# A change to a kernel

A Trainium2 kernel in raw Bass. Each change is traced through the code before it is run; then its result is given, and at the end why.

## The inputs

From the reference program:

~~~python
D_MODEL = 1024
BATCH = 1
SEQ = 256
DEPTH = 2
D_FF = 2816
MLA_HEADS = 4
MLA_Q_LORA = 384
MLA_KV_LORA = 256
MLA_NOPE = 128
MLA_ROPE = 64
MLA_V = 128
MLA_W = MLA_HEADS * MLA_V
MLSTM_HEADS = 4
MLSTM_DH = 128
MLSTM_W = MLSTM_HEADS * MLSTM_DH
MLSTM_CONV = 4
RET_HEADS = 4
RET_DH = 128
RET_W = RET_HEADS * RET_DH
N_BRANCH = 3
Q_BLOCK = 128
CHUNK = 128
ROPE_THETA = 10000.0
NORM_EPS = 1e-5
NEG_INF = -1e30
DN_ALPHA = (2 * DEPTH) ** 0.25
DN_BETA = (8 * DEPTH) ** -0.25
IN_SPLITS = (MLA_Q_LORA, MLA_KV_LORA, MLA_ROPE,
             MLSTM_W, MLSTM_W, MLSTM_W,
             MLSTM_HEADS, MLSTM_HEADS, MLSTM_W,
             RET_W, RET_W, RET_W, RET_W,
             N_BRANCH * D_MODEL)
IN_COLS = sum(IN_SPLITS)
kernel_name = 'hybrid_mla_mlstm_retention_macaron_deepnorm'
~~~

The reference program's inputs, by name, type and shape:

~~~text
x: float32 [1, 256, 1024]
positions: int32 [1, 256]
ffn1_w_gate: float32 [2, 1024, 2816]
ffn1_w_up: float32 [2, 1024, 2816]
ffn1_w_down: float32 [2, 2816, 1024]
ln1_g: float32 [2, 1024]
ln1_b: float32 [2, 1024]
w_in: float32 [2, 1024, 7880]
mla_q_norm_g: float32 [2, 384]
mla_w_uq: float32 [2, 384, 768]
mla_kv_norm_g: float32 [2, 256]
mla_w_ukv: float32 [2, 256, 1024]
mlstm_conv_w: float32 [2, 4, 1024]
mlstm_conv_b: float32 [2, 1024]
mlstm_gate_b: float32 [2, 8]
mlstm_norm_g: float32 [2, 512]
ret_norm_g: float32 [2, 512]
w_br_mla: float32 [2, 512, 1024]
w_br_mlstm: float32 [2, 512, 1024]
w_br_ret: float32 [2, 512, 1024]
gate_b: float32 [2, 3, 1024]
w_out: float32 [2, 1024, 1024]
ln2_g: float32 [2, 1024]
ln2_b: float32 [2, 1024]
ffn2_w_gate: float32 [2, 1024, 2816]
ffn2_w_up: float32 [2, 1024, 2816]
ffn2_w_down: float32 [2, 2816, 1024]
ln3_g: float32 [2, 1024]
ln3_b: float32 [2, 1024]
~~~

## The kernel

This version passes the check below. Parts that the changes do not touch are left out, as marked.

~~~python
from contextlib import ExitStack
import concourse.bass as bass
import numpy as np
from concourse import mybir
F32 = mybir.dt.float32
F32R = mybir.dt.float32r
I32 = mybir.dt.int32
ALU = mybir.AluOpType
ACT = mybir.ActivationFunctionType
AX = mybir.AxisListType
P = 128
DEPTH, SEQ, D_MODEL, D_FF = 2, 256, 1024, 2816
TT = SEQ // P
KC = D_MODEL // P
HEADS, DH = 4, 128
ROPE = 64
Q_LORA, KV_LORA = 384, 256
QC, VC = Q_LORA // P, KV_LORA // P
# ... lines 19 to 21 left out
MLA_SCALE = (DH + ROPE) ** -0.5
# ... lines 23 to 25 left out
FB = 256
NF = D_FF // FB
# ... lines 28 to 34 stand in the diff
MIX_BASE = U_FFN
N_UNITS = DEPTH * U_LAYER
C_MQ, C_MV, C_GATES, C_MO = 704, 1728, 2240, 2248
C_RQ, C_RK, C_RV, C_RG, C_GL = 2760, 3272, 3784, 4296, 4808
PARAM_SIZES = dict(ln_g=24, ln_b=24, q_g=QC, kv_g=VC, conv_w=CONV * 8, conv_b=8, ml_g=4, rt_g=4,
                   gate_b=24, i_b=1, f_b=1)
# ... lines 41 to 83 left out
def build(nc, a):
# ... lines 85 to 96 left out
    def sem(name):
        return ctx.enter_context(nc.semaphore(name))
# ... lines 99 to 101 left out
    cos_r, sin_r, cos_m, sin_m = (tables[:, n, :] for n in range(4))
    r_raw = region(4 * RING * UNIT)
    raw, wlo = place("raw", [P, RING, UNIT], F32, r_raw), place("wlo", [P, RING, UNIT], F32R, r_raw)
# ... lines 105 to 133 left out
    rg = place("rg", [P, HEADS, SEQ], F32, r_u2 + 4096)
# ... lines 135 to 139 left out
    row_i = place("row_i", [HEADS, SEQ], F32, r_rows)
    row_f = place("row_f", [HEADS, SEQ], F32, r_rows + 1024)
# ... lines 142 to 162 left out
    mo = place("mo", [P, HEADS, SEQ], F32, r_b + 8192)
# ... lines 164 to 168 left out
    rq = place("rq", [P, HEADS, SEQ], F32, r_rq)
# ... lines 170 to 175 left out
    ps = ctx.enter_context(nc.psum_tensor("ps", [P, 8, 512], F32))
# ... lines 177 to 179 left out
    def par_col(l, name, n):
        o = PARAM_AT[name] + n
        return par_all[:, l, o:o + 1]
    ident, ones = C("ident"), C("ones")
# ... lines 184 to 189 stand in the diff
    zeros_ready = sem("zeros_ready")
    silu_done, prod_done, hid_hi, hid_lo = sem("silu_done"), sem("prod_done"), sem("hid_hi"), sem("hid_lo")
# ... lines 192 to 205 left out
    rot_copied, rot_parts, rotated = sem("rot_copied"), sem("rot_parts"), sem("rotated")
    conv_pad, conv_copied, conv_tap, qk_silu = sem("conv_pad"), sem("conv_copied"), sem("conv_tap"), sem("qk_silu")
    q_copied, k_copied, v_copied = sem("q_copied"), sem("k_copied"), sem("v_copied")
    k_done = sem("k_done")
    mo_ready, rg_ready = sem("mo_ready"), sem("rg_ready")
# ... lines 211 to 213 left out
    f_pre, f_abs, f_exp, f_log = sem("f_pre"), sem("f_abs"), sem("f_exp"), sem("f_log")
# ... lines 215 to 222 left out
    y_hi, y_lo = sem("y_hi"), sem("y_lo")
    gates_ready, gate_used = sem("gates_ready"), sem("gate_used")
# ... lines 225 to 230 stand in the diff
        return 2 * l + w
    def step_no(l, w, j):
# ... lines 233 to 236 left out
        return nth_ffn(l, w) * (NF - 2) + j
    def tile_no(stage, t):
# ... lines 239 to 246 stand in the diff
    def flat(ap):
        return ap.rearrange("p a b -> p (a b)")
    def halves(ap):
        return ap.rearrange("p (a b) -> p a b", a=2)
# ... lines 251 to 264 stand in the diff
    def _(sp):
        for s, n in ((gates_ready, 1), (branch_added, 1)):
            sp.sem_inc(s, n)
        def load_x(t):
            sp.dma_start(z[:, t, :], a["x"][0, t * P:(t + 1) * P, :]).then_inc(x_loaded[t], 16)
        sp.dma_start(cst[:, 0:2 * P], a["consts"][:, 0:2 * P]).then_inc(square_loaded, 16)
        load_x(0)
        def load(n, src, shape):
            if n >= RING:
                sp.wait_ge(w_used, done_no(n - RING))
            sp.dma_start(raw[:, n % RING, 0:int(np.prod(shape))].rearrange("p (a b) -> p a b", a=shape[0]), src)\
              .then_inc(w_loaded[n % RING], 16)
        def chunks(src):
            return src.rearrange("(k p) n -> p k n", p=P)
        def load_in(l, m, lo, n):
            load(l * U_LAYER + MIX_BASE + m, chunks(a["w_in"][l, :, lo:lo + n]), (KC, n))
# ... lines 281 to 283 left out
        def ffn(l, w):
# ... lines 285 to 290 left out
            if l == w == 0:
                first = raw[:, 0, :].rearrange("p (a b) -> p a b", a=KC)
                src = cols(wg, 0)
                sp.dma_start(first[:, 0:KC // 2, :], src[:, 0:KC // 2, :]).then_inc(half_loaded, 16)
                sp.dma_start(first[:, KC // 2:, :], src[:, KC // 2:, :]).then_inc(w_loaded[0], 16)
# ... lines 296 to 299 left out
            for j in range(1, NF):
                load(base + 3 * j - 1, cols(wg, j), (KC, FB))
                load(base + 3 * j, cols(wu, j), (KC, FB))
                load(base + 3 * j + 1, rows(j - 1), (2, D_MODEL))
            load(base + 3 * NF - 1, rows(NF - 1), (2, D_MODEL))
        def mixer(l):
            m0 = l * U_LAYER + MIX_BASE
            load_half(l, 0, C_MV, 0)
# ... lines 308 to 321 stand in the diff
                    else:
                        load_in(l, m + i, c + 256 * i, 256)
# ... lines 324 to 333 stand in the diff
            ffn(l, 1)
        sp.wait_ge(x_ready, half_no(3 * DEPTH - 1, 1, 1))
        for i, dst in enumerate((g_row, b_row)):
            sp.dma_start(dst[:, :], a["ln_rows"][DEPTH - 1, 2, i, :].partition_broadcast(P)).then_inc(rows_loaded, 16)
        for half in range(2 * TT):
            t, part = half // 2, slice(512 * (half % 2), 512 * (half % 2) + 512)
            sp.wait_ge(out_ready, half + 1)
            sp.dma_start(a["out"][0, t * P:(t + 1) * P, part], z[:, t, part]).then_inc(out_stored, 16)
        sp.wait_ge(out_stored, 2 * TT * 16)
    @block.gpsimd
    def _(pool):
        pool.memset(rows_all[:, :], 0.0).then_inc(zeros_ready, 1)
        pool.wait_ge(w_loaded[2], 16)
# ... lines 347 to 351 left out
        for n in range(4):
# ... lines 353 to 357 left out
            pool.tensor_scalar(turns[:, :], ang[:, :], 1 / TWO_PI, quarter, ALU.mult, ALU.add).then_inc(angle_step, 1)
            pool.wait_ge(angle_step, s0 + 2)
            pool.tensor_scalar(turns[:, :], turns[:, :], ROUND, None, ALU.add).then_inc(angle_step, 1)
# ... lines 361 to 368 left out
            pool.tensor_scalar(ang[:, :], ang[:, :], quarter * TWO_PI, None, ALU.add).then_inc(angle_step, 1)
# ... lines 370 to 374 left out
                               ALU.mult).then_inc(sign_ready, 1)
# ... lines 376 to 382 stand in the diff
            nth = nth_ffn(l, w)
            def tile_silu(t):
# ... lines 385 to 388 left out
                act.activation(silu[:, t * SEQ:(t + 1) * SEQ], ps[:, TILE_BANK[t], 0:SEQ], ACT.Silu).then_inc(tok_silu, 1)
# ... lines 390 to 394 left out
            def silu_of(j):
# ... lines 396 to 400 left out
                act.activation(silu[:, :], gsum[:, :], ACT.Silu).then_inc(silu_done, 1)
# ... lines 402 to 432 left out
        def layer_norm(l, w):
            turn = l * 3 + w
            act.activation(warm[:, :], C("eps", 1), ACT.Sqrt)
            for t in range(TT):
                act.wait_ge(ln_var, tile_no(turn, t))
                act.activation(std[:, t:t + 1], mv[:, t, 1:2], ACT.Sqrt,
                               bias=C("eps", 1, 1)).then_inc(ln_std, 1)
# ... lines 440 to 445 left out
        def mixer(l):
            m0 = l * U_LAYER + MIX_BASE
            def copy(dst, job, lo=0, n=512, func=ACT.Copy, src=slice(0, P)):
                return act.activation(dst, ps[src, BANK[job], lo:lo + n], func)
# ... lines 450 to 455 left out
            def exps(h):
                act.wait_ge(s_negmax, l * 4 + (h + 1))
                for q, (c0, c1) in enumerate(((0, P), (P, 3 * P))):
                    last = act.activation(sc[:, h % 2, c0:c1], sc[:, h % 2, c0:c1], ACT.Exp,
                                          bias=mx[:, h, q:q + 1], accum_out=rowsum[:, h, q:q + 1])
                last.then_inc(s_exp, 1)
            def pt_copy(h):
                act.wait_ge(p_turned, l * 4 + (h + 1))
                copy(pt[:, h % 2, :], f"T{h}", 0, 384).then_inc(p_copied, 1)
            def bc_copy(h):
                act.wait_ge(bc_done, l * 4 + (h + 1))
                copy(bc[:, h % 2, :], f"bc{h}").then_inc(bc_copied, 1)
# ... lines 468 to 470 left out
            def norm_std(n):
                act.wait_ge(h_vars, l * 4 + (n + 1))
                if n:
                    act.wait_ge(h_scaled, l * 4 + n)
                act.activation(ht_rs[:, :], ps[:, BANK[f"{'mr'[n // 2]}_var{n % 2}"], :], ACT.Sqrt,
                               scale=1.0 / DH, bias=C("eps", 1)).then_inc(h_std, 1)
# ... lines 477 to 484 left out
            copy(flat(lat[:, 0:2, :]), "c0").then_inc(lat_copied, 1)
            hi(m0 + 6)
            act.wait_ge(w_used, done_no(m0 + 3))
            copy(flat(lat[:, 2:4, :]), "c1").then_inc(lat_copied, 1)
            hi(m0 + 7)
            act.wait_ge(w_used, done_no(m0 + 4))
            copy(lat[:, 4, :], "c2", 0, SEQ).then_inc(lat_copied, 1)
            for p0 in (0, ROPE):
                copy(rot[p0:p0 + ROPE, 0:SEQ], "c2", SEQ, SEQ, src=slice(0, ROPE))
            for i in range(4):
# ... lines 495 to 500 stand in the diff
            act.activation(lat_rs[:, SEQ:], ps[:, BANK["rms"], SEQ:], ACT.Sqrt, scale=1.0 / KV_LORA,
                           bias=C("eps", 1)).then_inc(lat_std, 1)
            for i in range(4):
# ... lines 504 to 526 stand in the diff
            act.activation(row_t[:, :], row_t[:, :], ACT.Ln, bias=C("one")[0:HEADS, :]).then_inc(f_log, 1)
            act.wait_ge(conv_tap, l * 32 + 32)
# ... lines 529 to 590 stand in the diff
                        for c in range(2):
                            last = act.activation(gate[:, 2 * i + c, :], ps[:, GATE_BANK[i], c * SEQ:(c + 1) * SEQ],
                                                  ACT.Sigmoid, bias=par_col(l, "gate_b", KC * b + 4 * h + 2 * i + c))
# ... lines 594 to 602 stand in the diff
        act.wait_ge(w_loaded[0], 16)
        act.activation(whi[:, 0, UNIT // 2:], raw[:, 0, UNIT // 2:], ACT.Copy).then_inc(w_hi, 1)
        scale_x(0, 1)
        hi(1)
        hi(2)
        for l in range(DEPTH):
# ... lines 609 to 617 left out
    def _(dve):
        def lo(n):
            dve.wait_ge(w_hi, done_no(n))
            dve.tensor_tensor(w_low(n), raw[:, n % RING, 0:size_of(n)], whi[:, n % RING, 0:size_of(n)].bitcast(F32),
                              ALU.subtract).then_inc(w_lo, 1)
# ... lines 623 to 702 left out
        def layer_norm(l, w):
            turn = l * 3 + w
            last_turn = turn == 3 * DEPTH - 1
            def measure(b):
                if b < 3:
                    dve.wait_ge(y_bank, turn * 3 + (b + 1))
                else:
                    dve.wait_ge(w_used, done_no(l * U_LAYER + (U_FFN, MIX_BASE + U_MIX, U_LAYER)[w] - 1))
                dve.bn_stats(stats[:, b // 2, b % 2, :], ps[:, b, :]).then_inc(ln_stats, 1)
            def aggregate(t):
                dve.wait_ge(ln_stats, turn * 4 + (2 * t + 2))
                dve.bn_aggr(mv[:, t, :], flat(stats[:, t, :, :])).then_inc(ln_var, 1)
# ... lines 715 to 718 left out
            def store_rows(t):
# ... lines 720 to 724 left out
                for c in range(2):
                    part = slice(512 * c, 512 * c + 512)
                    dve.wait_ge(rows_scaled, 2 * t + c + 1)
                    dve.scalar_tensor_tensor(out=z[:, t, part], in0=z[:, t, part], scalar=rstd[:, t:t + 1],
                                             in1=b_row[:, part], op0=ALU.mult, op1=ALU.add).then_inc(out_ready, 1)
# ... lines 730 to 758 left out
        def mixer(l):
# ... lines 760 to 762 left out
            def rotate(r, dst, cos, sin, n=2):
                def wide(x):
                    return halves(x[:, :]) if n == 2 else x[:, 0:SEQ]
                factors = [twice(t) if n == 2 else t for t in (cos, sin)]
                dve.wait_ge(sin_ready, 1)
                dve.wait_ge(rot_copied, l * 6 + (r + 1))
                dve.tensor_tensor(wide(rot), wide(rot), factors[0], ALU.mult)
                dve.tensor_tensor(wide(rot_sw), wide(rot_sw), factors[1], ALU.mult).then_inc(rot_parts, 1)
                dve.wait_ge(rot_parts, l * 6 + (r + 1))
                if dst is None:
                    for i in range(2):
                        r_h = slice(ROPE * i, ROPE * i + ROPE)
                        last = dve.tensor_tensor(q_rope[r_h, i::2, :], wide(rot)[r_h], wide(rot_sw)[r_h], ALU.add)
                    last.then_inc(rotated, 1)
                else:
                    dve.tensor_tensor(dst, wide(rot), wide(rot_sw), ALU.add).then_inc(rotated, 1)
            def conv(i):
                dve.wait_ge(conv_copied, l * 4 + (i + 1))
                dve.wait_ge(conv_pad, l + 1)
                for n, tap in enumerate(range(CONV - 1, -1, -1)):
                    for c, j in enumerate((2 * i, 2 * i + 1)):
                        col = par_col(l, "conv_w", 8 * tap + j)
                        shifted = conv_in[:, j, tap:tap + SEQ]
                        if n == 0:
                            dve.tensor_scalar(ml_qk[:, j, :], shifted, col, par_col(l, "conv_b", j),
                                              ALU.mult, ALU.add).then_inc(conv_tap, 1)
                        else:
                            dve.wait_ge(conv_tap, l * 32 + (8 * i + 2 * (n - 1) + c + 1))
                            stt(ml_qk[:, j, :], shifted, col, ALU.mult, ml_qk[:, j, :], ALU.add).then_inc(conv_tap, 1)
            def scores(h):
# ... lines 793 to 795 left out
                stt(sc[:, h % 2, :], ps[:, BANK[f"S{h}"], 0:384], MLA_SCALE, ALU.mult, C("mask"),
                    ALU.add).then_inc(s_masked, 1)
# ... lines 798 to 819 left out
            def args(h):
# ... lines 821 to 828 left out
                stt(sc[:, h % 2, SEQ:384], bc[:, h % 2, P:SEQ], a_col[:, 1, h:h + 1], ALU.subtract,
                    C("pmask", P, SEQ), ALU.add).then_inc(decay_arg, 1)
# ... lines 831 to 847 left out
            def center(n):
                p = n % 2
                dve.wait_ge(h_means, l * 4 + (n + 1))
                stt(ht[:, p, :], ps[:, BANK[f"{'mr'[n // 2]}_mean{p}"], :], -1.0 / DH, ALU.mult, ht[:, p, :],
                    ALU.add).then_inc(h_centred, 1)
                dve.wait_ge(h_centred, l * 4 + (n + 1))
                if n:
                    dve.wait_ge(h_vars, l * 4 + n)
                dve.tensor_tensor(ht_sq[:, :], ht[:, p, :], ht[:, p, :], ALU.mult).then_inc(h_squared, 1)
            def normalise(n):
# ... lines 858 to 866 left out
                dve.wait_ge(mo_ready if n < 2 else rg_ready, l * 2 + (p + 1))
# ... lines 868 to 889 left out
            for t in range(TT):
                dve.tensor_copy(ml_v[:, t, :], ps[:, BANK[f"mv{t}"], :]).then_inc(v_copied, 1)
# ... lines 892 to 915 left out
            conv(1)
# ... lines 917 to 942 stand in the diff
            dve.wait_ge(log_f, l + 1)
            dve.tensor_tensor_scan(row_t[:, :], row_f[:, :], row_m[:, SEQ:], 0.0, ALU.add,
                                   ALU.add).then_inc(g_row_ready, 1)
            dve.wait_ge(g_row_ready, l + 1)
            dve.tensor_tensor(row_i[:, :], row_i[:, :], row_t[:, :], ALU.subtract).then_inc(a_row_ready, 1)
            dve.wait_ge(a_row_ready, l + 1)
            dve.tensor_tensor_scan(row_m[:, 0:SEQ], row_i[:, :], row_i[:, :], 0.0, ALU.max,
# ... lines 950 to 956 stand in the diff
            dve.wait_ge(a_turned, l + 1)
            dve.tensor_copy(flat(a_col[:, :, :]), ps[:, BANK["aT"], 0:TT * HEADS]).then_inc(a_copied, 1)
# ... lines 959 to 1014 stand in the diff
                        dst = merged[:, 4 * h + 2 * c:4 * h + 2 * c + 2, :]
                        if b == 0:
                            stt(dst, halves(ps[:, BRANCH_BANK[c], :]), 1.0 / ALPHA, ALU.mult, part, ALU.mult)\
                                .then_inc(branch_added, 1)
                        else:
                            stt(part, halves(ps[:, BRANCH_BANK[c], :]), 1.0 / ALPHA, ALU.mult, part, ALU.mult)\
                                .then_inc(gate_used, 1)
                    for c in range(2):
                        if b:
                            dst = merged[:, 4 * h + 2 * c:4 * h + 2 * c + 2, :]
                            dve.wait_ge(gate_used, l * 8 + (4 * b + 2 * h + c - 3))
                            dve.wait_ge(branch_added, turn * 4 + (2 * h + c - 2))
                            dve.tensor_tensor(dst, dst, gate[:, 2 * c:2 * c + 2, :], ALU.add).then_inc(branch_added, 1)
                    if b == 2:
                        for i in (2 * h, 2 * h + 1):
                            part = slice(2 * i, 2 * i + 2)
                            dve.wait_ge(branch_added, turn * 4 + (i + 2))
                            dve.tensor_copy(mhi[:, part, :], merged[:, part, :]).then_inc(m_hi, 1)
# ... lines 1033 to 1042 stand in the diff
                          ALU.subtract).then_inc(half_lo, 1)
        dve.wait_ge(x_upper, 1)
        split_x(0, 0, 1)
        dve.wait_ge(w_hi, 1)
        dve.tensor_tensor(w_low(0)[:, UNIT // 2:], raw[:, 0, UNIT // 2:], whi[:, 0, UNIT // 2:].bitcast(F32),
                          ALU.subtract).then_inc(w_lo, 1)
# ... lines 1049 to 1063 left out
    def _(pe):
# ... lines 1065 to 1090 left out
        def features(out, n, width, cols, xh, xl, n_k):
            wh, wl = slot(n, width)
            for kk in range(n_k):
                last = tile3(out, wh[:, kk, cols], wl[:, kk, cols], xh(kk), xl(kk), kk == 0, kk == n_k - 1)
            return last
        def x_h(kk):
            return xhi[:, kk, :]
        def x_l(kk):
            return xlo[:, kk, :]
        def two_chunks(bank, n, width=256, n_k=KC, xh=x_h, xl=x_l):
# ... lines 1101 to 1146 left out
        def ffn(l, w):
# ... lines 1148 to 1150 left out
            def tile_gate(t):
                for half in range(2):
                    pe.wait_ge(x_upper if half else x_lower, tile_no(stage, t))
                    seed(t, half)
                    if stage or half:
                        pe.wait_ge(w_lo, done_no(base))
# ... lines 1157 to 1162 left out
            def tile_up(t):
                pe.wait_ge(w_lo, done_no(base + 1))
# ... lines 1165 to 1175 left out
            for j in range(1, NF):
                gate, up, down = base + 3 * j - 1, base + 3 * j, base + 3 * j + 1
                pe.wait_ge(w_lo, done_no(gate))
# ... lines 1179 to 1184 left out
                pe.wait_ge(w_lo, done_no(up))
# ... lines 1186 to 1202 left out
                pe.wait_ge(w_lo, done_no(down))
# ... lines 1204 to 1208 left out
            pe.wait_ge(w_lo, done_no(down + 1))
            pe.wait_ge(hid_lo, step_no(l, w, NF - 1))
            last_rows(down + 1, (pick, chunks_of(hhi_last, hlo_last)), stage + 1)
        def mixer(l):
            m0 = l * U_LAYER + MIX_BASE
            stage = l * 3 + 1
            def project(m, job):
                pe.wait_ge(w_lo, done_no(m0 + m))
                two_chunks(BANK[job], m0 + m).then_inc(w_used, 1)
            def values_half(m, jobs, half):
                pe.wait_ge(w_lo, done_no(m0 + m))
                for t, job in enumerate(jobs):
                    for kk in range(KC // 2):
                        last = tile_columns(ps[:, BANK[job], :], m0 + m, kk, half * KC // 2 + kk, t,
                                            half == kk == 0, half == 1 and kk == KC // 2 - 1)
                last.then_inc(w_used, 1)
# ... lines 1225 to 1259 left out
            def ret_scores(h):
                key_scores(f"rS{h}", rq, rk, h).then_inc(rt_scored, 1)
# ... lines 1262 to 1278 left out
            def first_values(t, half):
                pe.wait_ge(w_lo, done_no(m0 + half))
# ... lines 1281 to 1290 left out
            project(2, "c0")
# ... lines 1292 to 1299 stand in the diff
            pe.wait_ge(lat_squared, l * 3 + 3)
            for c in range(QC):
                pe.matmul(ps[:, BANK["rms"], 0:SEQ], ones, lat_sq[:, c, :], start=c == 0, stop=c == QC - 1)
            for c in range(QC, QC + VC):
                last = pe.matmul(ps[:, BANK["rms"], SEQ:], ones, lat_sq[:, c, :], start=c == QC,
                                 stop=c == QC + VC - 1)
            last.then_inc(lat_summed, 1)
            pe.wait_ge(lat_copied, l * 3 + 1)
# ... lines 1308 to 1314 stand in the diff
            for i in range(2):
                k = m0 + 9 + i
                pe.wait_ge(w_lo, done_no(k))
# ... lines 1318 to 1326 left out
            pe.wait_ge(w_lo, done_no(k))
# ... lines 1328 to 1337 left out
            for t in range(TT):
                if t == 0:
                    pe.wait_ge(rot_copied, l * 6 + 2)
                else:
                    pe.wait_ge(q_copied, l * 2 + 2)
                tok = slice(t * P, (t + 1) * P)
                for kk in range(VC):
# ... lines 1345 to 1366 stand in the diff
            mla_scores(2)
# ... lines 1368 to 1371 left out
            for t in range(TT):
# ... lines 1373 to 1379 stand in the diff
            mla_turn(3)
            pe.wait_ge(floor_ready, l + 1)
            pe.wait_ge(s_masked, l * 4 + 4)
# ... lines 1383 to 1390 stand in the diff
            pe.wait_ge(p_copied, l * 4 + 4)
            ml_scores(0)
# ... lines 1393 to 1399 stand in the diff
            ml_values(1)
# ... lines 1401 to 1414 stand in the diff
            ml_values(2)
            pe.wait_ge(ml_probs, l * 4 + 3)
            ml_values(3)
            pe.wait_ge(rotated, l * 6 + 6)
            pe.wait_ge(ml_probs, l * 4 + 4)
            ret_scores(0)
# ... lines 1421 to 1446 stand in the diff
                            pe.wait_ge(mo_ready, l * 2 + i + 1)
                        two_chunks(GATE_BANK[i], k).then_inc(w_used, 1)
# ... lines 1449 to 1453 left out
                            means(3)
# ... lines 1455 to 1461 stand in the diff
                    elif h:
                        pe.wait_ge(branch_added, turn * 4 + 3)
                    else:
                        pe.wait_ge(branch_added, turn * 4 + 1)
                        pe.wait_ge(rg_ready, l * 2 + 2)
                        pe.wait_ge(y_lo, l * 6 + (2 * b + 2))
                    for c in range(4):
                        last = features(ps[:, BRANCH_BANK[c // 2], (c % 2) * SEQ:(c % 2 + 1) * SEQ], k, 512,
                                        slice(c * P, (c + 1) * P), lambda kk: yhi[:, b, kk, :],
                                        lambda kk: ylo[:, b, kk, :], HEADS)
                    last.then_inc(w_used, 1)
            def merged_chunks(i):
                def pick(kk, t):
# ... lines 1475 to 1481 stand in the diff
                    for t in range(TT):
                        seed(t, 0)
                        seed(t, 1)
                if i < MIX_OUT - 1:
                    last = tile_rows(k, 0, merged_chunks(i))
                if i < MIX_OUT - 2:
# ... lines 1488 to 1497 left out
def lay_out(inputs):
# ... lines 1499 to 1502 left out
    uq = np.asarray(inputs["mla_w_uq"]).reshape(DEPTH, Q_LORA, 2, 2, DH + ROPE)
    a["mla_w_uq"] = np.concatenate([uq[..., :DH].reshape(DEPTH, Q_LORA, 2, 2 * DH),
                                    uq[..., DH:].reshape(DEPTH, Q_LORA, 2, 2 * ROPE)], axis=3)\
        .reshape(DEPTH, Q_LORA, -1)
    ln = [[np.asarray(inputs[f"ln{i}_{c}"]) for c in "gb"] for i in (1, 2, 3)]
# ... lines 1508 to 1516 stand in the diff
        ln_g=columns(np.concatenate([g for g, _ in ln], axis=1)),
        ln_b=columns(np.concatenate([b for _, b in ln], axis=1)),
        q_g=columns(inputs["mla_q_norm_g"]), kv_g=columns(inputs["mla_kv_norm_g"]),
        conv_w=columns(np.asarray(inputs["mlstm_conv_w"]).reshape(DEPTH, -1)),
# ... lines 1521 to 1527 stand in the diff
    return {n: np.ascontiguousarray(v) for n, v in a.items()}
# ... lines 1529 to 1539 left out
~~~

## The check

Each version is built for the chip and then run in the instruction-level simulator with its race detector on. The run must end, and the outputs must be finite and agree with the reference within bounds. A version can fail by a data race, a semaphore race, a deadlock, NaN or inf, wrong values, a read of memory that it has not written, or a refusal by the build. The simulator fills memory that was never written with NaN and refuses most reads of bytes that still belong to an earlier tile. The race detector takes semaphore waits and drains, with what follows from them, as order. Queue order serves between TensorE's matmuls and transposes, except in the row-tile case below; on another engine it does not order a compute instruction's write after an earlier compute instruction's read, whatever the distance. It also counts as data races, when nothing orders them, two engines on one PSUM bank and 32-partition quadrant, reads included; two matmuls from different row tiles of one tiling mode into one bank and quadrant; and two Pool instructions in which different Q7 cores both read or both write the same 16 partitions, the cores being counted from each operand's start partition. A wait on an engine's compute instruction covers its earlier compute instructions. Most reads of SBUF or PSUM bytes last written under another tensor's name are refused, padding included.

## Change 1, to the kernel above

~~~diff
--- before.py
+++ after.py
@@ -28,7 +28,8 @@
 UNIT = 2048
 RING = 5
 U_FFN = 3 * NF
-MIX_FIXED, MIX_LOOP, MIX_OUT = 23, 18, 4
+MIX_FIXED, MIX_LOOP, MIX_OUT = 22, 18, 4
+C2 = 228
 U_MIX = MIX_FIXED + MIX_LOOP + MIX_OUT
 U_LAYER = 2 * U_FFN + U_MIX
 FFN_BASE = (0, U_FFN + U_MIX)
@@ -184,6 +185,7 @@
     square_loaded, const_loaded = sem("square_loaded"), sem("const_loaded")
     x_loaded, out_stored = [sem(f"x_loaded{t}") for t in range(TT)], sem("out_stored")
     w_loaded = [sem(f"w_loaded{s}") for s in range(RING)]
+    c2_loaded = sem("c2_loaded")
     w_hi, w_lo, w_used = sem("w_hi"), sem("w_lo"), sem("w_used")
     angle_step, sin_ready, sign_ready = sem("angle_step"), sem("sin_ready"), sem("sign_ready")
     half_loaded, half_hi, half_lo = sem("half_loaded"), sem("half_hi"), sem("half_lo")
@@ -225,6 +227,9 @@
     branch_added, m_hi, m_lo = sem("branch_added"), sem("m_hi"), sem("m_lo")
     def done_no(n):
         return n + 1
+    def load_no(n):
+        own = [l * U_LAYER + MIX_BASE + 4 for l in range(DEPTH)]
+        return n // RING + 1 - sum(c <= n and c % RING == n % RING for c in own)
     def w_low(n):
         return wlo[:, n % RING, 0:size_of(n)]
     def nth_ffn(l, w):
@@ -239,8 +244,8 @@
         return stage * TT + t + 1
     def half_no(stage, t, half):
         return (stage * TT + t) * 2 + half + 1
-    MIX_SIZE = ([2048] * 4 + [KC * 192] + [2048] * 4 + [QC * 384] * 2 + [VC * 1024]
-                + [KC * 2 * HEADS] + [2048] * (MIX_FIXED - 13 + MIX_LOOP + MIX_OUT))
+    MIX_SIZE = ([2048] * 4 + [KC * C2] + [2048] * 4 + [QC * 384] * 2 + [VC * 1024]
+                + [2048] * (MIX_FIXED - 12 + MIX_LOOP + MIX_OUT))
     def size_of(n):
         k = n % U_LAYER - MIX_BASE
         return MIX_SIZE[k] if 0 <= k < U_MIX else UNIT
@@ -251,14 +256,14 @@
     def twice(table):
         return table.unsqueeze(1).broadcast_to([P, 2, SEQ])
     PROJ = ["c0", "c1", "c2", "qk0", "qk1", "qk2", "qk3", "qn0", "qr", "qn1", "kn0", "kn1", "v0", "v1",
-            "gates", "rq0", "rq1", "rk0", "rk1", "rv0", "rv1", "mo0", "mo1", "rg0", "rg1"]
+            "rq0", "rq1", "rk0", "rk1", "rv0", "rv1", "mo0", "mo1", "rg0", "rg1"]
     SMALL = ["rms", "S0", "S1", "T0", "T1", "pv0", "S2", "S3", "aT", "T2", "T3", "bc0", "bc1", "pv1",
              "mS0", "mS1", "mpv0", "mpv1", "bc2", "bc3", "m_mean0", "mS2", "mS3", "m_var0", "mpv2", "mpv3",
              "rS0", "rS1", "m_mean1", "rpv0", "rS2", "rS3", "m_var1", "r_mean0", "rpv1", "r_var0",
              "r_mean1", "r_var1"]
     BANK = {n: 4 + i % 4 for i, n in enumerate(PROJ)} | {n: i % 4 for i, n in enumerate(SMALL)}
     BANK |= {"mv0": 6, "mv1": 7}
-    GATE_BANK, BRANCH_BANK = (5, 6), (7, 4)
+    GATE_BANK, BRANCH_BANK = (4, 5), (6, 7)
     FFN_GATE, FFN_UP, TILE_BANK = 6, 4, (6, 4)
     block = ctx.enter_context(nc.Block())
     @block.sync
@@ -308,14 +313,18 @@
             load_half(l, 1, C_MV, 1)
             load_in(l, 2, 0, 256)
             load_in(l, 3, 256, 256)
-            load_in(l, 4, 512, 192)
+            n = m0 + 4
+            sp.wait_ge(w_used, done_no(n - RING))
+            dst = raw[:, n % RING, 0:KC * C2].rearrange("p (a b) -> p a b", a=KC)
+            for c0, lo, width in ((0, 512, 192), (192, C_GATES, HEADS), (C2 - HEADS, C_GATES + HEADS, HEADS)):
+                sp.dma_start(dst[:, :, c0:c0 + width], chunks(a["w_in"][l, :, lo:lo + width]))\
+                  .then_inc(c2_loaded, 16)
             for i in range(4):
                 load_in(l, 5 + i, C_MQ + 256 * i, 256)
             for i in range(2):
                 load(m0 + 9 + i, chunks(a["mla_w_uq"][l, :, 384 * i:384 * i + 384]), (QC, 384))
             load(m0 + 11, chunks(a["mla_w_ukv"][l, :, :]), (VC, 1024))
-            load_in(l, 12, C_GATES, 2 * HEADS)
-            for m, c in ((13, C_RQ), (15, C_RK), (17, C_RV), (19, C_MO), (21, C_RG)):
+            for m, c in ((12, C_RQ), (14, C_RK), (16, C_RV), (18, C_MO), (20, C_RG)):
                 for i in range(2):
                     if c == C_RV:
                         load_half(l, m + i, c, i)
@@ -324,10 +333,10 @@
             for b in range(3):
                 for h in range(2):
                     for i in range(2):
-                        load_in(l, 23 + 6 * b + 3 * h + i, C_GL + b * D_MODEL + 512 * h + 256 * i, 256)
-                    load(m0 + 25 + 6 * b + 3 * h, chunks(a["w_br"][l, b, :, 512 * h:512 * h + 512]), (HEADS, 512))
+                        load_in(l, 22 + 6 * b + 3 * h + i, C_GL + b * D_MODEL + 512 * h + 256 * i, 256)
+                    load(m0 + 24 + 6 * b + 3 * h, chunks(a["w_br"][l, b, :, 512 * h:512 * h + 512]), (HEADS, 512))
             for i in range(MIX_OUT):
-                load(m0 + 41 + i, chunks(a["w_out"][l, 256 * i:256 * i + 256, :]), (2, D_MODEL))
+                load(m0 + 40 + i, chunks(a["w_out"][l, 256 * i:256 * i + 256, :]), (2, D_MODEL))
         for l in range(DEPTH):
             ffn(l, 0)
             mixer(l)
@@ -376,7 +385,10 @@
     @block.scalar
     def _(act):
         def hi(n):
-            act.wait_ge(w_loaded[n % RING], (n // RING + 1) * 16)
+            if n % U_LAYER == MIX_BASE + 4:
+                act.wait_ge(c2_loaded, (n // U_LAYER + 1) * 48)
+            else:
+                act.wait_ge(w_loaded[n % RING], load_no(n) * 16)
             act.activation(whi[:, n % RING, 0:size_of(n)], raw[:, n % RING, 0:size_of(n)], ACT.Copy).then_inc(w_hi, 1)
         def ffn(l, w):
             base = l * U_LAYER + FFN_BASE[w]
@@ -495,6 +507,10 @@
                 p0, p1 = 32 * i, 32 * (1 - i % 2)
                 last = copy(rot_sw[p0:p0 + 32, 0:SEQ], "c2", SEQ, SEQ, src=slice(p1, p1 + 32))
             last.then_inc(rot_copied, 1)
+            act.activation(row_i[:, :], ps[ROPE:ROPE + HEADS, BANK["c2"], SEQ:], ACT.Identity,
+                           bias=par_col(l, "i_b", 0)[ROPE:ROPE + HEADS, :])
+            act.activation(row_f[:, :], ps[96:96 + HEADS, BANK["c2"], SEQ:], ACT.Identity,
+                           bias=par_col(l, "f_b", 0)[96:96 + HEADS, :]).then_inc(f_pre, 1)
             hi(m0 + 8)
             act.wait_ge(lat_summed, l + 1)
             act.activation(lat_rs[:, 0:SEQ], ps[:, BANK["rms"], 0:SEQ], ACT.Sqrt, scale=1.0 / Q_LORA, bias=C("eps", 1))
@@ -504,23 +520,24 @@
                 act.wait_ge(w_used, done_no(m0 + 5 + i))
                 act.activation(conv_in[:, 2 * i:2 * i + 2, CONV - 1:PADW], halves(ps[:, BANK[f"qk{i}"], :]),
                                ACT.Copy).then_inc(conv_copied, 1)
-                hi(m0 + 9 + i)
+                if i < 3:
+                    hi(m0 + 9 + i)
             act.wait_ge(w_used, done_no(m0 + 9))
             copy(flat(q_nope[:, 0:2, :]), "qn0").then_inc(q_copied, 1)
             act.wait_ge(w_used, done_no(m0 + 10))
             act.wait_ge(rotated, l * 6 + 1)
             swap("qr", 32).then_inc(rot_copied, 1)
             copy(flat(q_nope[:, 2:4, :]), "qn1").then_inc(q_copied, 1)
-            hi(m0 + 13)
+            hi(m0 + 12)
             act.wait_ge(k_done, l + 1)
             copy(flat(k_nope[:, 0:2, :]), "kn0").then_inc(k_copied, 1)
             copy(flat(k_nope[:, 2:4, :]), "kn1").then_inc(k_copied, 1)
-            hi(m0 + 14)
+            hi(m0 + 13)
             act.wait_ge(conv_tap, l * 32 + 16)
             act.activation(ml_qk[:, 0:4, :], ml_qk[:, 0:4, :], ACT.Silu).then_inc(qk_silu, 1)
             exps(0)
             exps(1)
-            hi(m0 + 15)
+            hi(m0 + 14)
             act.wait_ge(f_abs, l + 1)
             act.activation(row_t[:, :], row_t[:, :], ACT.Exp, scale=-1.0).then_inc(f_exp, 1)
             act.wait_ge(f_exp, l + 1)
@@ -529,62 +546,62 @@
             act.activation(ml_qk[:, 4:8, :], ml_qk[:, 4:8, :], ACT.Silu).then_inc(qk_silu, 1)
             pt_copy(0)
             pt_copy(1)
-            hi(m0 + 16)
+            hi(m0 + 15)
             act.wait_ge(gm_row_ready, l + 1)
             act.activation(row_m[:, SEQ:], row_t[:, :], ACT.Exp, scale=-1.0).then_inc(floor_ready, 1)
-            act.wait_ge(w_used, done_no(m0 + 13))
+            act.wait_ge(w_used, done_no(m0 + 12))
             act.wait_ge(rotated, l * 6 + 2)
             swap("rq0", 64).then_inc(rot_copied, 1)
             exps(2)
             exps(3)
-            hi(m0 + 17)
-            act.wait_ge(w_used, done_no(m0 + 14))
+            hi(m0 + 16)
+            act.wait_ge(w_used, done_no(m0 + 13))
             act.wait_ge(rotated, l * 6 + 3)
             swap("rq1", 64).then_inc(rot_copied, 1)
             act.wait_ge(mla_done, l * 2 + 1)
             pt_copy(2)
             pt_copy(3)
-            hi(m0 + 18)
+            hi(m0 + 17)
             bc_copy(0)
             bc_copy(1)
-            act.wait_ge(w_used, done_no(m0 + 15))
+            act.wait_ge(w_used, done_no(m0 + 14))
             act.wait_ge(rotated, l * 6 + 4)
             swap("rk0", 64).then_inc(rot_copied, 1)
             decay(0)
             decay(1)
-            hi(m0 + 19)
-            act.wait_ge(w_used, done_no(m0 + 16))
+            hi(m0 + 18)
+            act.wait_ge(w_used, done_no(m0 + 15))
             act.wait_ge(rotated, l * 6 + 5)
             swap("rk1", 64).then_inc(rot_copied, 1)
-            hi(m0 + 20)
+            hi(m0 + 19)
             act.wait_ge(h_ready, l * 4 + 2)
             bc_copy(2)
             bc_copy(3)
-            hi(m0 + 21)
+            hi(m0 + 20)
             decay(2)
             decay(3)
             norm_std(0)
+            hi(m0 + 21)
+            act.wait_ge(w_used, done_no(m0 + 18))
+            copy(flat(mo[:, 0:2, :]), "mo0", func=ACT.Sigmoid).then_inc(mo_ready, 1)
             hi(m0 + 22)
             act.wait_ge(w_used, done_no(m0 + 19))
-            copy(flat(mo[:, 0:2, :]), "mo0", func=ACT.Sigmoid).then_inc(mo_ready, 1)
+            copy(flat(mo[:, 2:4, :]), "mo1", func=ACT.Sigmoid).then_inc(mo_ready, 1)
+            norm_std(1)
             hi(m0 + 23)
             act.wait_ge(w_used, done_no(m0 + 20))
-            copy(flat(mo[:, 2:4, :]), "mo1", func=ACT.Sigmoid).then_inc(mo_ready, 1)
-            norm_std(1)
+            copy(flat(rg[:, 0:2, :]), "rg0", func=ACT.Silu).then_inc(rg_ready, 1)
             hi(m0 + 24)
             act.wait_ge(w_used, done_no(m0 + 21))
-            copy(flat(rg[:, 0:2, :]), "rg0", func=ACT.Silu).then_inc(rg_ready, 1)
-            hi(m0 + 25)
-            act.wait_ge(w_used, done_no(m0 + 22))
             copy(flat(rg[:, 2:4, :]), "rg1", func=ACT.Silu).then_inc(rg_ready, 1)
             for b in range(3):
                 turn = l * 3 + b
                 for h in range(2):
                     for i in range(3):
-                        hi(m0 + 26 + 6 * b + 3 * h + i)
+                        hi(m0 + 25 + 6 * b + 3 * h + i)
                         if i == 2:
                             continue
-                        act.wait_ge(w_used, done_no(m0 + 23 + 6 * b + 3 * h + i))
+                        act.wait_ge(w_used, done_no(m0 + 22 + 6 * b + 3 * h + i))
                         act.wait_ge(branch_added, turn * 4 + (2 + i if h else 1))
                         if b == h == 0:
                             act.wait_ge(ml_summed, l * 4 + 4)
@@ -594,9 +611,9 @@
                         last.then_inc(gates_ready, 1)
                         if b == h == 0:
                             norm_std(2 + i)
+            hi(m0 + 43)
             hi(m0 + 44)
             hi(m0 + 45)
-            hi(m0 + 46)
         scale_x(0, 0)
         act.wait_ge(half_loaded, 16)
         act.activation(whi[:, 0, 0:UNIT // 2], raw[:, 0, 0:UNIT // 2], ACT.Copy).then_inc(half_hi, 1)
@@ -917,26 +934,20 @@
             lo(m0 + 10)
             lo(m0 + 11)
             conv(2)
+            rotate(1, None, cos_m, sin_m)
             lo(m0 + 12)
-            rotate(1, None, cos_m, sin_m)
-            lo(m0 + 13)
             dve.wait_ge(w_used, done_no(m0 + 11))
             for t in range(TT):
                 dve.tensor_copy(v_mla[:, t, :], ps[:, BANK[f"v{t}"], :]).then_inc(v_copied, 1)
-            lo(m0 + 14)
+            lo(m0 + 13)
             scores(0)
             scores(1)
-            gbank = ps[0:HEADS, BANK["gates"], :]
-            dve.wait_ge(w_used, done_no(m0 + 12))
-            dve.tensor_scalar(row_i[:, :], gbank[:, 0:SEQ], par_col(l, "i_b", 0)[0:HEADS, :], None, ALU.add)
-            dve.tensor_scalar(row_f[:, :], gbank[:, SEQ:], par_col(l, "f_b", 0)[0:HEADS, :], None,
-                              ALU.add).then_inc(f_pre, 1)
             dve.wait_ge(f_pre, l + 1)
             stt(row_t[:, :], row_f[:, :], -1.0, ALU.mult, row_f[:, :], ALU.max).then_inc(f_abs, 1)
             probs(0)
             probs(1)
             conv(3)
-            lo(m0 + 15)
+            lo(m0 + 14)
             dve.wait_ge(f_log, l + 1)
             dve.memset(row_m[:, SEQ:], 0.0)
             stt(row_f[:, :], row_f[:, :], 0.0, ALU.min, row_t[:, :], ALU.subtract).then_inc(log_f, 1)
@@ -950,7 +961,7 @@
                                    ALU.max).then_inc(m_row_ready, 1)
             dve.wait_ge(m_row_ready, l + 1)
             dve.tensor_tensor(row_t[:, :], row_t[:, :], row_m[:, 0:SEQ], ALU.add).then_inc(gm_row_ready, 1)
-            lo(m0 + 16)
+            lo(m0 + 15)
             y_mla(0)
             scores(2)
             scores(3)
@@ -959,56 +970,56 @@
             probs(2)
             probs(3)
             rotate(2, rq[:, 0:2, :], cos_r, sin_r)
+            lo(m0 + 16)
+            rotate(3, rq[:, 2:4, :], cos_r, sin_r)
             lo(m0 + 17)
-            rotate(3, rq[:, 2:4, :], cos_r, sin_r)
-            lo(m0 + 18)
             args(0)
             args(1)
             y_mla(1)
             weigh(0)
             weigh(1)
             rotate(4, rk[:, 0:2, :], cos_r, sin_r)
-            lo(m0 + 19)
+            lo(m0 + 18)
             ml_out(0)
             ml_out(1)
             rotate(5, rk[:, 2:4, :], cos_r, sin_r)
-            lo(m0 + 20)
+            lo(m0 + 19)
             center(0)
             args(2)
             args(3)
             weigh(2)
             weigh(3)
-            dve.wait_ge(w_used, done_no(m0 + 18))
+            dve.wait_ge(w_used, done_no(m0 + 17))
             for t in range(TT):
                 dve.tensor_copy(rv[:, t, :], ps[:, BANK[f"rv{t}"], :]).then_inc(v_copied, 1)
-            lo(m0 + 21)
+            lo(m0 + 20)
             ml_out(2)
             ml_out(3)
             ret_probs(0)
             ret_probs(1)
-            lo(m0 + 22)
+            lo(m0 + 21)
             normalise(0)
             center(1)
             ret_out(0)
             ret_probs(2)
             ret_probs(3)
+            lo(m0 + 22)
+            center(2)
             lo(m0 + 23)
-            center(2)
-            lo(m0 + 24)
             normalise(1)
             ret_out(1)
-            lo(m0 + 25)
+            lo(m0 + 24)
             for b in range(3):
                 turn = l * 3 + b
                 for h in range(2):
-                    lo(m0 + 26 + 6 * b + 3 * h)
+                    lo(m0 + 25 + 6 * b + 3 * h)
                     if b == h == 0:
                         center(3)
                         normalise(2)
-                    lo(m0 + 27 + 6 * b + 3 * h)
+                    lo(m0 + 26 + 6 * b + 3 * h)
                     if b == h == 0:
                         normalise(3)
-                    dve.wait_ge(w_used, done_no(m0 + 25 + 6 * b + 3 * h))
+                    dve.wait_ge(w_used, done_no(m0 + 24 + 6 * b + 3 * h))
                     dve.wait_ge(gates_ready, turn * 4 + (2 * h + 3))
                     for c in range(2):
                         part = gate[:, 2 * c:2 * c + 2, :]
@@ -1033,10 +1044,10 @@
                             dve.wait_ge(m_hi, l * 4 + (i + 1))
                             dve.tensor_tensor(mlo[:, part, :], merged[:, part, :], mhi[:, part, :].bitcast(F32),
                                               ALU.subtract).then_inc(m_lo, 1)
-                    lo(m0 + 28 + 6 * b + 3 * h)
+                    lo(m0 + 27 + 6 * b + 3 * h)
+            lo(m0 + 43)
             lo(m0 + 44)
             lo(m0 + 45)
-            lo(m0 + 46)
         scale_x(0, 0)
         dve.wait_ge(half_hi, 1)
         dve.tensor_tensor(w_low(0)[:, 0:UNIT // 2], raw[:, 0, 0:UNIT // 2], whi[:, 0, 0:UNIT // 2].bitcast(F32),
@@ -1292,8 +1303,8 @@
             project(3, "c1")
             pe.wait_ge(w_lo, done_no(m0 + 4))
             pe.wait_ge(v_copied, l * 6 + 1)
-            features(ps[:, BANK["c2"], 0:SEQ], m0 + 4, 192, slice(0, P), x_h, x_l, KC)
-            last = features(ps[0:ROPE, BANK["c2"], SEQ:], m0 + 4, 192, slice(P, 192), x_h, x_l, KC)
+            features(ps[:, BANK["c2"], 0:SEQ], m0 + 4, C2, slice(0, P), x_h, x_l, KC)
+            last = features(ps[0:C2 - P, BANK["c2"], SEQ:], m0 + 4, C2, slice(P, C2), x_h, x_l, KC)
             last.then_inc(w_used, 1)
             pe.wait_ge(v_copied, l * 6 + 2)
             project(5, "qk0")
@@ -1308,7 +1319,7 @@
             project(6, "qk1")
             pe.wait_ge(lat_copied, l * 3 + 2)
             project(7, "qk2")
-            pe.wait_ge(rot_copied, l * 6 + 1)
+            pe.wait_ge(f_pre, l + 1)
             project(8, "qk3")
             pe.wait_ge(lat_lo, l + 1)
             q_h, q_l = latent(0)
@@ -1345,22 +1356,16 @@
                     last = tile3(ps[:, BANK[f"v{t}"], :], lhi[:, QC + kk, tok], llo[:, QC + kk, tok],
                                  wv[0][:, kk, :, P:256], wv[1][:, kk, :, P:256], kk == 0, kk == VC - 1)
             last.then_inc(w_used, 1)
-            pe.wait_ge(w_lo, done_no(m0 + 12))
-            pe.wait_ge(k_copied, l * 2 + 1)
-            for i in range(2):
-                last = features(ps[0:HEADS, BANK["gates"], i * SEQ:(i + 1) * SEQ], m0 + 12, 2 * HEADS,
-                                slice(i * HEADS, (i + 1) * HEADS), x_h, x_l, KC)
-            last.then_inc(w_used, 1)
             pe.wait_ge(rotated, l * 6 + 2)
             mla_scores(0)
             mla_scores(1)
-            pe.wait_ge(k_copied, l * 2 + 2)
-            project(13, "rq0")
+            pe.wait_ge(k_copied, l * 2 + 1)
+            project(12, "rq0")
             mla_turn(0)
             pe.wait_ge(lat_std, l + 1)
             mla_turn(1)
-            pe.wait_ge(v_copied, l * 6 + 4)
-            project(14, "rq1")
+            pe.wait_ge(k_copied, l * 2 + 2)
+            project(13, "rq1")
             pe.wait_ge(s_masked, l * 4 + 1)
             mla_values(0)
             pe.wait_ge(s_masked, l * 4 + 2)
@@ -1373,7 +1378,8 @@
                 last = pe.matmul(ps[:, BANK["aT"], t * HEADS:(t + 1) * HEADS], row_i[:, t * P:(t + 1) * P],
                                  ident[0:HEADS, 0:HEADS], start=True, stop=True)
             last.then_inc(a_turned, 1)
-            project(15, "rk0")
+            pe.wait_ge(v_copied, l * 6 + 3)
+            project(14, "rk0")
             pe.wait_ge(y_lo, l * 6 + 1)
             mla_turn(2)
             pe.wait_ge(s_masked, l * 4 + 3)
@@ -1383,8 +1389,8 @@
             spread(0)
             pe.wait_ge(a_copied, l + 1)
             spread(1)
-            pe.wait_ge(f_pre, l + 1)
-            project(16, "rk1")
+            pe.wait_ge(v_copied, l * 6 + 4)
+            project(15, "rk1")
             pe.wait_ge(p_copied, l * 4 + 3)
             mla_values(1)
             pe.wait_ge(qk_silu, l * 2 + 2)
@@ -1393,7 +1399,7 @@
             pe.wait_ge(bc_copied, l * 4 + 1)
             ml_scores(1)
             pe.wait_ge(rot_copied, l * 6 + 4)
-            values_half(17, ("rv0", "rv1"), 0)
+            values_half(16, ("rv0", "rv1"), 0)
             pe.wait_ge(bc_copied, l * 4 + 2)
             ml_values(0)
             pe.wait_ge(y_lo, l * 6 + 2)
@@ -1401,14 +1407,14 @@
             pe.wait_ge(ml_probs, l * 4 + 2)
             spread(2)
             spread(3)
-            values_half(18, ("rv0", "rv1"), 1)
+            values_half(17, ("rv0", "rv1"), 1)
             pe.wait_ge(h_ready, l * 4 + 2)
             means(0)
             ml_scores(2)
             pe.wait_ge(bc_copied, l * 4 + 3)
             ml_scores(3)
             pe.wait_ge(rot_copied, l * 6 + 5)
-            project(19, "mo0")
+            project(18, "mo0")
             pe.wait_ge(bc_copied, l * 4 + 4)
             variances(0)
             pe.wait_ge(h_centred, l * 4 + 1)
@@ -1421,26 +1427,26 @@
             pe.wait_ge(h_std, l * 4 + 1)
             ret_scores(1)
             pe.wait_ge(rot_copied, l * 6 + 6)
-            project(20, "mo1")
+            project(19, "mo1")
             pe.wait_ge(h_ready, l * 4 + 4)
             means(1)
             pe.wait_ge(v_copied, l * 6 + 6)
             ret_values(0)
             ret_scores(2)
             ret_scores(3)
-            project(21, "rg0")
+            project(20, "rg0")
             pe.wait_ge(h_centred, l * 4 + 2)
             variances(1)
             pe.wait_ge(rt_copied, l * 2 + 1)
             means(2)
             pe.wait_ge(rt_probs, l * 4 + 3)
             ret_values(1)
-            project(22, "rg1")
+            project(21, "rg1")
             for b in range(3):
                 turn = l * 3 + b
                 for h in range(2):
                     for i in range(2):
-                        k = m0 + 23 + 6 * b + 3 * h + i
+                        k = m0 + 22 + 6 * b + 3 * h + i
                         pe.wait_ge(w_lo, done_no(k))
                         pe.wait_ge(gates_ready, turn * 4 + (2 + i if h else 1))
                         if b == h == 0:
@@ -1455,7 +1461,7 @@
                         elif b == h == 0:
                             pe.wait_ge(h_centred, l * 4 + 3)
                             variances(3)
-                    k = m0 + 25 + 6 * b + 3 * h
+                    k = m0 + 24 + 6 * b + 3 * h
                     pe.wait_ge(w_lo, done_no(k))
                     if h and b:
                         pe.wait_ge(gate_used, l * 8 + (4 * b - 2))
@@ -1475,7 +1481,7 @@
                     return mhi[:, 2 * i + kk, t * P:(t + 1) * P], mlo[:, 2 * i + kk, t * P:(t + 1) * P]
                 return pick
             for i in range(MIX_OUT):
-                k = m0 + 41 + i
+                k = m0 + 40 + i
                 pe.wait_ge(w_lo, done_no(k))
                 pe.wait_ge(m_lo, l * 4 + (i + 1))
                 if i == 0:
@@ -1508,9 +1514,9 @@
     a["ln_rows"] = np.stack([np.stack(pair, axis=1) for pair in ln], axis=1)
     def columns(v):
         return np.asarray(v).reshape(DEPTH, -1, P).transpose(0, 2, 1)
-    def rows_as_column(v):
+    def rows_as_column(v, row):
         out = np.zeros((DEPTH, P, 1), np.float32)
-        out[:, :HEADS, 0] = v
+        out[:, row:row + HEADS, 0] = v
         return out
     gate_b = np.asarray(inputs["mlstm_gate_b"])
     parts = dict(
@@ -1521,7 +1527,7 @@
         conv_b=columns(inputs["mlstm_conv_b"]),
         ml_g=columns(inputs["mlstm_norm_g"]), rt_g=columns(inputs["ret_norm_g"]),
         gate_b=columns(np.asarray(inputs["gate_b"]).reshape(DEPTH, -1)),
-        i_b=rows_as_column(gate_b[:, :HEADS]), f_b=rows_as_column(gate_b[:, HEADS:]))
+        i_b=rows_as_column(gate_b[:, :HEADS], ROPE), f_b=rows_as_column(gate_b[:, HEADS:], 96))
     assert all(parts[n].shape[2] == s for n, s in PARAM_SIZES.items())
     a["params"] = np.concatenate([parts[n] for n in PARAM_SIZES], axis=2)
     a["consts"] = constants()
~~~

### Trace

1. The hunks in order.
- Sizes: MIX_FIXED goes 23→22 and C2 = 228 is new. U_MIX = 44, U_LAYER = 110, MIX_BASE = 33.
- New semaphore `c2_loaded`; new `load_no`; MIX_SIZE[4] = 8·228 = 1824, and the 64-wide gates unit is gone.
- PROJ loses "gates"; GATE_BANK becomes (4,5) and BRANCH_BANK (6,7).
- Sync queue: unit 4 comes in by three DMAs into `raw`; the units behind the removed gates unit shift by one.
- Scalar: `hi` has a special case; `row_i` and `row_f` are now written by ACT from PSUM partitions 64 and 96; `f_pre` moves there; `hi` indices shift.
- Vector: gate reads are removed and `lo` indices shift.
- TensorE: c2 has 228 columns, the gates matmul is removed, and waits are re-aimed.
- Host: bias columns move to rows 64 and 96.

2. Unit counts. MIX_SIZE has 4+1+4+2+1 = 12 entries, then 22-12+18+4 = 32, total 44 = U_MIX. Fixed units end at 21 (rg1), the loop covers 22 to 39, and the output units are 40 to 43. The last loop trip (b=2, h=1) has k = 24+12+3 = 39. `hi(m0 + 25 + 6*b + 3*h + i)` ends at 42, then 43, 44, 45, of which two belong to the next FFN, as before. `lo` matches. Nothing is skipped: the fixed part of `hi` runs 9, 10, 11 (`if i < 3`), then 12 onward to 24. The counts agree.

3. Does `load_no` match the increments? Layer 0 has m0+4 = 37, slot 37%5 = 2. Layer 1 has 147, slot 2. Unit 32 in slot 2 needs 32//5+1 = 7 loads. Unit 42 would be 9, less one = 8, which is right because 37 no longer increments `w_loaded[2]`. Unit 152 gives 31-2 = 29, also right. For unit 37, `c2_loaded` must reach 48, and for 147 it must reach 96. Three DMAs share one semaphore, but the wait asks for the full total, so no partial fill passes. The layer 1 DMAs wait on `w_used` of unit 142, far after the first 48 was consumed. No semaphore race is seen.

4. What do the three DMAs write? Destination is `raw[:, 2, 0:1824]` seen as [8, 228]. The tuple gives columns 0:192, then 192:196, then C2-HEADS = 224, so 224:228. Columns 196:224 of each of the 8 blocks are written by none of them. That is 28·8 = 224 floats per partition. First trip: floats 196..223; a middle block, a=4: 912+196 = 1108..1135; last, a=7: 1596+196 = 1792..1819.

5. Who reads them? `act.activation(whi[:, n % RING, 0:size_of(n)], raw[:, n % RING, 0:size_of(n)], ACT.Copy)` with size_of(37) = 1824 reads all of them under the name `raw`. Could they be harmless leftovers? The slot's previous unit is 32, the last FFN unit, size UNIT = 2048. Its DMA wrote all 2048 floats as `raw`. After that, Vector's `lo(32)` wrote `w_low(n)`, which is `wlo[:, n % RING, 0:size_of(n)]`. `place("raw", ...)` and `place("wlo", ...)` both sit at `r_raw` with the same [P, RING, UNIT] shape, so `wlo` covers exactly the same bytes.

6. Did `lo(32)` really run before the read? `sp.wait_ge(w_used, done_no(n - RING))` waits for unit 32 to be used by TensorE, and `pe.wait_ge(w_lo, done_no(down + 1))` precedes that use, with down+1 = 32. So on every schedule the gap was last written as `wlo` when the c2 DMAs land. The DMAs rename 200 of 228 columns per block, and the remaining 28 stay `wlo`. The check refuses most reads of bytes last written under another tensor's name, padding included. Nothing printed fills columns 196:224 as `raw`. In the old code the read width (1536) equalled the DMA width (192·8), and the other units are likewise fully loaded, so this read is new. This one stays open as a failure.

7. The values in the gap would be finite residues, giving c2 output rows 68..95, which nobody reads: `row_i` takes 64:68 and `row_f` 96:100. So numerics alone would not suffer.

8. The operands. The matmul output `ps[0:100]` has M = 100, N = 256, within one bank (6). The second group opens with its own start flag in the same bank as the first, but the first group is complete, and only bits are cleared, not data. PSUM reads start at 64 and 96, with biases sliced at the same partitions; the outputs start at 0. Host rows 64 and 96 hold the biases. DMA widths of 4 are contiguous runs of 16 bytes. Nothing illegal shows.

9. Banks after the shift: rq0 6, rq1 7, rk0 4, rk1 5, rv 6/7, mo0 4, mo1 5, rg0 6, rg1 7. rq0 follows kn0 in bank 6, closed by `k_copied` +1, and rq1 follows kn1 by +2. rk0 follows v0 in bank 4 by `v_copied` +3, and rk1 follows v1 by +4. rv0/rv1 need both rq swaps, closed by `rot_copied` +4. mo0 needs +5 and mo1 +6, both present. rg0/rg1 follow rv by `v_copied` +6. The gate jobs wait `mo_ready` i+1 for banks 4 and 5. The branch waits `rg_ready` 2 for banks 6 and 7. qk3 reuses c2's bank 6 and waits `f_pre`, which is attached to the last ACT read of it. These hold.

10. Does moving `f_pre` create a cycle? ACT issues it after the c2 copies, which need only unit m0+4. Vector's wait on `f_pre` comes later, and TensorE's wait before project 8 depends on ACT only. No cycle appears.

11. Is ACT's earlier write of `row_i`/`row_f` ordered after Pool's `rows_all` memset, if that covers `r_rows`? The wait on `zeros_ready` and the placement of `rows_all` are left out, so this stays unsettled. Across layers, layer 0's reads of `row_i` (`aT`) and `row_f` precede work that gates layer 1.

12. Weighing: the gap read in step 5 happens on every schedule, in layer 0's `hi(m0 + 4)`, before ACT reaches the moved row writes. The possible memset race of step 11 is unproven. The forecast is a refused read of `raw[:, 2, 196:224]`-type bytes, last written as `wlo`.

Verdict before the run: it reads memory that it has not written, or goes out of bounds (chance of passing: 9 in 100).

### Result

The version read memory that it had not written, or went out of bounds.

~~~text
RuntimeError: Attempt to read data for sbuf tensor raw_52 (id: 9) accessed memory that's potentially conflicting with
  - wlo_53 (line 89, 
~~~

## Why change 1 failed

Another version passed the same check. Against the failing version:

~~~diff
--- before.py
+++ after.py
@@ -316,7 +316,7 @@
             n = m0 + 4
             sp.wait_ge(w_used, done_no(n - RING))
             dst = raw[:, n % RING, 0:KC * C2].rearrange("p (a b) -> p a b", a=KC)
-            for c0, lo, width in ((0, 512, 192), (192, C_GATES, HEADS), (C2 - HEADS, C_GATES + HEADS, HEADS)):
+            for c0, lo, width in ((0, 512, 192), (192, C_GATES, 32), (C2 - HEADS, C_GATES + HEADS, HEADS)):
                 sp.dma_start(dst[:, :, c0:c0 + width], chunks(a["w_in"][l, :, lo:lo + width]))\
                   .then_inc(c2_loaded, 16)
             for i in range(4):
@@ -1357,9 +1357,9 @@
                                  wv[0][:, kk, :, P:256], wv[1][:, kk, :, P:256], kk == 0, kk == VC - 1)
             last.then_inc(w_used, 1)
             pe.wait_ge(rotated, l * 6 + 2)
+            pe.wait_ge(k_copied, l * 2 + 1)
             mla_scores(0)
             mla_scores(1)
-            pe.wait_ge(k_copied, l * 2 + 1)
             project(12, "rq0")
             mla_turn(0)
             pe.wait_ge(lat_std, l + 1)
~~~

The three DMAs for unit `m0 + 4` fill columns 0:192, 192:196 and 224:228 of each 228-column block. That is 200 of 228, so 28 columns are left in each of 8 blocks: 224 floats per partition.

`hi` then copies `raw[:, n % RING, 0:size_of(n)]`, all 1824 floats. In layer 0 this is unit 37, slot 2. Unit 32 used that slot before, and its `lo` wrote all 2048 floats through `w_low`, under the name `wlo`. `raw` and `wlo` share `r_raw`. The DMAs wait for `w_used` of unit 32, so the gap always holds `wlo` bytes when ACT reads it. The message names exactly this pair; unit 37 as the instance is likely, since the message gives no index.

The deciding rule is the checker's, shown by the message: most reads of bytes last written under another tensor's name are refused, this copy's among them.

In the repair, `(192, C_GATES, 32)` makes the widths 192 + 32 + 4 = 228. The gap now receives real weights as `raw`, so this fault is cured and not merely silenced. The second hunk concerns another matter: it puts the wait on `k_copied` back in front of `mla_scores(0)`, where the removed gates block had held it. It does not touch `raw`.

By the code, a chip would not be harmed by this fault (not run). The residues are finite and ordered by semaphores, and they reach only c2 output rows 68 to 95. The row reads take 64 to 67 and 96 to 99.

The trace in hindsight. The forecast was right. Steps 4 to 6 decided it: the unwritten columns 196:224, the full-width read in `hi`, and the earlier `lo(32)` write under `wlo`. Recounted, the figures hold: 224 floats per partition, gap ranges 196..223, 1108..1135 and 1792..1819, units 37 and 147 both in slot 2, and load counts 7, 8 and 29. The trace has a gap. Step 9 checked the `k_copied` wait only for the reuse of bank 6 by `rq0`. It did not ask whether `mla_scores(0)` still came after ACT's copy into `k_nope`. In the failing version no printed wait orders that, since `rotated` +2 needs only `rot_copied` +2, which ACT signals before the `kn0` copy. This is a likely second fault, a data race, which the run did not report; the body of `mla_scores` is left out, so the text cannot settle it. Step 11 rested on left-out lines, the placement of `rows_all` and the waits on `zeros_ready`. The failing result does not settle that doubt. The other version keeps the same ACT row writes and passed the race detector, which settles it for the checker only. Step 7's view that the numbers would not suffer agrees with the code but was not run.

To carry over. When several narrow DMAs build one padded block, add their widths against the width that the next instruction reads. If they leave a gap in a reused slot, find which tensor name last wrote those bytes.
